# A change to a kernel

A Trainium2 kernel in raw Bass. Each change is traced through the code before it is run; then its result is given, and at the end why.

## The inputs

From the reference program:

~~~python
D_MODEL = 1024
BATCH = 1
SEQ = 128
DEPTH = 2
DEC_BATCH = 1
DEC_SEQ = 512
PAST_LEN = 128
GRID_W = 64
ROPE_THETA = 10000.0
EPS = 1e-6
Q_BLOCK = 128
N_BRANCH = 4
BRANCH_W = D_MODEL // 4
GDN_HEADS = 4
GDN_DK = BRANCH_W // GDN_HEADS
GDN_DV = BRANCH_W // GDN_HEADS
GDN_CHUNK = 64
CONV_K = 5
DIFF_HEADS = 4
DIFF_DV = BRANCH_W // DIFF_HEADS
DIFF_DQK = DIFF_DV // 2
SGU_GROUPS = 4
SGU_DIM = BRANCH_W // SGU_GROUPS
SPATIAL_CHUNK = 128
GQA_HEADS = 4
GQA_KV_HEADS = 2
GQA_DH = BRANCH_W // GQA_HEADS
N_GROUPS = 4
EXPERTS_PER_GROUP = 4
N_EXPERTS = N_GROUPS * EXPERTS_PER_GROUP
TOP_K_INNER = 2
D_EXPERT = D_MODEL // 4
IN_COLS = sum(IN_WIDTHS)
kernel_name = 'hybrid_diffusion_prefix_trunk'
~~~

The reference program's inputs, by name, type and shape:

~~~text
x_prompt: float32 [1, 128, 1024]
x_sample: float32 [1, 512, 1024]
state_gdn: float32 [1, 2, 2, 4, 64, 64]
cache_diff_k: float32 [1, 2, 128, 4, 64]
cache_diff_v: float32 [1, 2, 128, 4, 64]
cache_gqa_k: float32 [1, 2, 128, 2, 64]
cache_gqa_v: float32 [1, 2, 128, 2, 64]
c: float32 [1, 1024]
c_ctx: float32 [1024]
ada_w: float32 [2, 1024, 6144]
ada_b: float32 [2, 6144]
norm1: float32 [2, 1024]
norm2: float32 [2, 1024]
w_in: float32 [2, 1024, 6928]
gdn_conv: float32 [2, 5, 768]
gdn_a_log: float32 [2, 2, 4]
gdn_dt_bias: float32 [2, 2, 4]
gdn_norm: float32 [2, 64]
diff_lambda: float32 [2, 4, 32]
diff_norm: float32 [2, 64]
sgu_norm: float32 [2, 256]
sgu_ws: float32 [2, 4, 128, 128]
sgu_b: float32 [2, 4, 128]
gqa_qnorm: float32 [2, 64]
gqa_knorm: float32 [2, 64]
w_branch: float32 [2, 4, 256, 1024]
w_out: float32 [2, 1024, 1024]
moe_wg: float32 [2, 1024, 4]
moe_bg: float32 [2, 4]
moe_we: float32 [2, 1024, 16]
moe_be: float32 [2, 16]
moe_w1: float32 [2, 16, 1024, 256]
moe_w3: float32 [2, 16, 1024, 256]
moe_w2: float32 [2, 16, 256, 1024]
final_norm: float32 [1024]
~~~

## The kernel

This version passes the check below. Parts that the changes do not touch are left out, as marked.

~~~python
import math
from contextlib import ExitStack
import numpy as np
import concourse.bass as bass
from concourse import mybir
F32 = mybir.dt.float32
I32 = mybir.dt.int32
ALU = mybir.AluOpType
ACT = mybir.ActivationFunctionType
AX = mybir.AxisListType
P = 128
D = 1024
KD = D // P
# ... lines 14 to 16 left out
NT = T // P
EPS = 1e-6
GRID_W = 64
H = 4
DK = 64
NQKV = 6
CONV = 5
CONV_IN = CTX + LAT + 4 * (CONV // 2)
CONV_OUT = CONV_IN - 2 * (CONV // 2)
QKV_COLS = NQKV * P
TOK_COLS = 2064
GATE_COL = QKV_COLS + TOK_COLS
C_GATE, C_AB, C_QB, C_KB, C_VB, C_U, C_V, C_QD, C_KD, C_VD = 0, 256, 272, 528, 784, 1040, 1296, 1552, 1808, 1936
NE, NG, EPG, FE = 16, 4, 4, 256
HS = 64
HU = 36
MT = HU // 2
NS = 6
VISITS = HU // NS
# ... lines 36 to 42 stand in the diff
    i = np.arange(P)
    lower = (i[:, None] >= i[None, :])
    upper = (i[:, None] <= i[None, :])
    parts, at, where = [], 0, {}
    def put(name, a):
        nonlocal at
        a = np.asarray(a, np.float32).reshape(P, -1)
        where[name] = (at, a.shape[1])
        at += a.shape[1]
        parts.append(a)
    put("ident", np.eye(P))
    put("ones", np.ones((P, P)))
    put("blockones", (i[:, None] // DK) == (i[None, :] // DK))
    put("tri0", upper)
    put("tri1", lower)
    put("neg0", np.where(upper, 0, MASKED))
    put("neg1", np.where(lower, 0, MASKED))
    put("before", i[:, None] < i[None, :])
    masks = []
    for s in LEVELS:
        pair = (i[:, None] // (2 * s)) == (i[None, :] // (2 * s))
# ... lines 64 to 69 stand in the diff
        nf = d // 4
        inv = (np.float32(10000.0) ** (-np.arange(nf, dtype=np.float32) / np.float32(nf))).astype(np.float32)
        ar, ac = row[:, None] * inv[None, :], col[:, None] * inv[None, :]
        c = np.concatenate([np.cos(ar), np.cos(ar), np.cos(ac), np.cos(ac)], 1)
        s = np.concatenate([-np.sin(ar), np.sin(ar), -np.sin(ac), np.sin(ac)], 1)
        put("cos_" + name, c.reshape(NT - 1, P, d).transpose(1, 0, 2))
        put("sin_" + name, s.reshape(NT - 1, P, d).transpose(1, 0, 2))
    put("first", np.tile(4.0 - np.arange(4), (P, 1)))
    put("tile_no", np.tile(np.arange(HU), (P, 1)))
    put("steps", np.tile(HS * np.arange(MAXT), (P, 1)))
# ... lines 80 to 87 left out
MODB = XT + KD * T
PTOK = MODB + 4 * D
MERGED = PTOK
OT = PTOK + NT * D
QPRE = PTOK + NT * TOK_COLS
OALL = QPRE + NQKV * CONV_IN
RING = OALL + NT * D
# ... lines 95 to 97 left out
class Own:
    def __init__(self, eng, sem):
        self.eng, self.sem, self.n = eng, sem, {}
    def tell(self, ins, sem):
        self.n[sem.name] = self.n.get(sem.name, 0) + 1
        ins.then_inc(sem, 1)
        self.eng.wait_ge(sem, self.n[sem.name])
    def link(self, ins):
        self.tell(ins, self.sem)
    def send(self, ins, sem):
        self.n[sem.name] = self.n.get(sem.name, 0) + 1
        ins.then_inc(sem, 1)
    def settle(self, sem):
        self.eng.wait_ge(sem, self.n[sem.name])
def build(nc, a, outs, where):
    ctx = ExitStack()
    ds = bass.ds
    with ctx:
# ... lines 116 to 128 left out
        psum = ctx.enter_context(nc.psum_tensor("psum", [P, 8, 512], F32))
# ... lines 130 to 135 left out
        def c_(name):
            at, w = where[name]
            return consts[:, at:at + w]
        def ar(at, *shape):
            n = int(np.prod(shape))
            v = arena[:, at:at + n]
            if len(shape) == 2:
                v = v.rearrange("p (a b) -> p a b", b=shape[1])
            elif len(shape) == 3:
                v = v.rearrange("p (a b c) -> p a b c", b=shape[1], c=shape[2])
            return v
# ... lines 147 to 154 left out
        def bank(i, n=1):
            return psum[:, i:i + n, :].rearrange("p a b -> p (a b)")
        ident, ones = c_("ident"), c_("ones")
# ... lines 158 to 166 left out
        Q = {n: ctx.enter_context(nc.semaphore(n)) for n in "scat g0 g1 f0 f1 f2 f3 wa0 wa1 wa2 wa3 wa4 wa5 wb0 wb1 wb2 wb3 wb4 wb5".split()}
# ... lines 168 to 176 left out
        def bc(v, shape, axis):
            return v.unsqueeze(axis).broadcast_to([P, *shape])
# ... lines 179 to 182 left out
        rows = ar(PTOK + NT * D, 6, 256)
# ... lines 184 to 195 left out
        def load_ada_half(sp, S, layer, n):
# ... lines 197 to 199 left out
            src = a["ada_w"][ds(layer, 1), kh * 512:(kh + 1) * 512, i * D:(i + 1) * D]
            sp.dma_start(ada_ring[n % 3], src.rearrange("a (k p) n -> p (a k) n", p=P)).then_inc(S[f"aw{n % 3}"], 16)
# ... lines 202 to 211 left out
        def ada_row(own, S, i, where_of):
            b, c0 = where_of(i)
            add = nc.vector.tensor_tensor(rows[:, i, :], psum[:, b, c0:c0 + 256], ada_b[:, i, :], ALU.add)
# ... lines 215 to 220 left out
        def store_ada(sp, S, layer):
            sp.wait_ge(S["row_done"], 6)
            for c in range(4):
                for st in range(2):
                    sp.dma_start(mod_rows[ds(layer, 1), st, :].rearrange("a (i c j) -> c a i j", i=6, c=4)[c],
                                 rows[CT * c + st:CT * c + st + 1, :, :]).then_inc(S["stored_mod"], 16)
# ... lines 227 to 276 left out
                act.dma_start(h[:, 1:NT, :], a["x_sample"][0].rearrange("(t p) d -> p t d", p=P)).then_inc(S0["loaded"], 16)
                act.dma_start(consts[:, :], a["consts"]).then_inc(S0["loaded"], 16)
                act.dma_start(ids[:, :], a["ids"]).then_inc(S0["loaded"], 16)
                act.wait_ge(S0["loaded"], 64)
# ... lines 281 to 287 stand in the diff
                        "vss")
        M = sems("merge", "lg0 lg1 lg2 h_in wo g1 wa0 wa1 own_a own_v own_p tr_ps tr_done sig up_ps prod sum "
                          "out_ps gprod")
        R = sems("route", "modb own_a own_v std xm xt_ps xt_done w_in lg_ps e_in e_out e2_in e2_out assign "
                          "rank_ps slots stored aw0 aw1 aw2 rows_in mod_ps row_done stored_mod")
        X = sems("exp", "f1 ids_in own_v st0 st1 xt_ps xt_done h_ps sig hdn "
                        "ht_ps ht_done y_ps y_v g2 fused")
        def modulate_tiles(eng_v, own, S, tmp, A_, B_, want=None):
            for t in range(NT):
# ... lines 297 to 301 left out
                own.tell(nc.vector.tensor_tensor(tmp[:, t % 2, :], tmp[:, t % 2, :], B_[:, st, :], ALU.add), S["xm"])
        GW = 256
# ... lines 304 to 310 left out
        def load_gate_weights(sp, sem, chunk):
            at = GATE_COL + chunk * GW
# ... lines 313 to 330 left out
        def gate_filler(pe, S, bank_of):
            issued = [0]
            def fill(n):
                for _ in range(min(n, GITEMS * KD - issued[0])):
                    i, k = issued[0] // KD, issued[0] % KD
                    c, part = i // PER_CHUNK, i % PER_CHUNK
                    if k == 0:
                        if part == 0 and c >= 2:
                            pe.wait_ge(S[f"gw{c % 2}"], 16 * (c // 2))
                        before = [j for j in range(i) if bank_of(j) == bank_of(i)]
                        if before:
                            pe.wait_ge(S["gl_done"], before[-1] + 1)
                    f, half = (part // 2) * P, (part % 2) * HT
                    ins = nc.tensor.matmul(psum[:, bank_of(i), 0:HT], gw[c % 2][:, k, f:f + P],
                                           gate_xt[:, k, half:half + HT], start=(k == 0), stop=(k == KD - 1))
                    if k == KD - 1:
                        ins.then_inc(S["gl_ps"], 1)
                    issued[0] += 1
            return fill
        def gate_evacuator(act, own, S, bank_of):
            copied = [0]
            def evac(n):
                n = min(n, GITEMS)
                for i in range(copied[0], n):
                    act.wait_ge(S["gl_ps"], i + 1)
                    if i >= 3:
                        act.wait_ge(S[f"gs{i % 3}"], 16 * (i // 3))
                    own.send(nc.scalar.activation(gout[:, i % 3, :], psum[:, bank_of(i), 0:HT], ACT.Copy), S["gl_done"])
                copied[0] = max(copied[0], n)
# ... lines 360 to 371 left out
        def load_modb(sp, sem, scale, shift):
            for j, (st, at) in enumerate(((0, scale), (1, scale), (0, shift), (1, shift))):
                sp.dma_start(modb[:, j, :], row_of(l, st, at * D)).then_inc(sem, 16)
        with nc.Block() as block:
# ... lines 376 to 402 left out
            def evacuate(i, copy):
                n, kind, x0, x1, x2 = items[i]
                src = psum[:, 4 + i % 4, :]
# ... lines 406 to 411 left out
            def _(pe):
# ... lines 413 to 420 left out
                def project(i):
                    n, kind, x0, x1, x2 = items[i]
# ... lines 423 to 459 left out
            def _(v):
# ... lines 461 to 468 left out
                for i in range(1, len(items), 2):
                    v.wait_ge(N1["proj_ps"], i + 1)
                    own.send(evacuate(i, lambda o, x: nc.vector.tensor_copy(o, x)), N1["evac_v"])
        qkv = ar(MODB, NQKV, CONV_OUT)
        o_all = ar(OALL, NT, D)
        g0 = RING
        kvtok = ar(g0, NT, 512)
        dtm = ar(g0 + 2560, 2, H, P)
        mm_ = ar(g0 + 3584, 2, H, P)
# ... lines 478 to 485 stand in the diff
        S_ = ar(g0 + 11264, 4, P)
        sig = ar(TMP, 2, CONV_OUT)
        convw = ar(TMP + 1300, CONV, NQKV)
# ... lines 489 to 494 left out
        gcols = sm(300, NT, 16)
        gbk = sm(380, NT, 16)
# ... lines 497 to 501 left out
        def pos(t):
            return 0 if t == 0 else 2 * (CONV // 2) + t * P
        def tiles_of(step):
# ... lines 505 to 518 stand in the diff
                clear(sp, "norm1")
                for k in range(CONV):
                    sp.dma_start(convw[:, k, :], a["gdn_conv"][ds(l, 1), k, :].rearrange("a (c p) -> p (a c)", p=P),
                                 allow_slow_non_contiguous=True).then_inc(G["conv_in"], 16)
                for dst, src in ((dtb, a["gdn_dt_bias"][ds(l, 1)].rearrange("a d h -> (a d h)")),
                                 (alog, a["gdn_a_log"][ds(l, 1)].rearrange("a d h -> (a d h)")),
                                 (gng, a["gdn_norm"][ds(l, 1)].rearrange("a d -> (a d)"))):
                    sp.dma_start(dst, src.partition_broadcast(P)).then_inc(G["tiny_in"], 16)
                move_gates(sp, G, 0, range(16))
                sp.wait_ge(G["s_new"], 8)
                for hf in range(2):
                    for d in range(2):
                        blocks = S_[hf * DK:(hf + 1) * DK, 2 * d:2 * d + 2, hf * DK:(hf + 1) * DK]
                        sp.dma_start(outs["state"][0, ds(l, 1), d, hf::2].rearrange("a c k v -> k (a c) v"), blocks)\
                          .then_inc(G["s_out"], 16)
                sp.wait_ge(G["s_out"], 64)
                for hf in range(2):
                    for d in range(2):
                        blocks = S_[hf * DK:(hf + 1) * DK, 2 * d:2 * d + 2, hf * DK:(hf + 1) * DK]
                        sp.dma_start(blocks, a["state_gdn"][0, ds(l, 1), d, hf::2].rearrange("a c k v -> k (a c) v"))\
                          .then_inc(G["s_in"], 16)
                sp.wait_ge(G["s_in"], 64)
# ... lines 541 to 543 left out
            def _(pe):
                fill = gate_filler(pe, G, gdn_gate_bank)
# ... lines 546 to 557 left out
                for t in range(NT):
                    if t >= 2:
                        pe.wait_ge(G["tr_done"], t - 1)
                    for c in range(4):
                        ins = nc.tensor.transpose(psum[:, 4 + t % 2, c * P:(c + 1) * P],
                                                  qkv[:, 2 + c, pos(t):pos(t) + P], ident)
                    ins.then_inc(G["tr_ps"], 1)
                    if t in (1, 3):
                        fill(KD)
                pe.wait_ge(G["la"], 1)
                for t in range(NT):
                    for d in range(2):
                        nc.tensor.matmul(psum[:, 0, t * 16 + 4 * d:t * 16 + 4 * d + 4], c_(f"tri{d}"),
                                         la[:, t, 4 * d:4 * d + 4], start=True, stop=True)
                    ins = nc.tensor.matmul(psum[:, 0, t * 16 + 8:t * 16 + 16], ones, la[:, t, :], start=True, stop=True)
# ... lines 573 to 579 stand in the diff
                            o = slice(hh * P, (hh + 1) * P)
                            ins = nc.tensor.matmul(psum[:, 4 + d, o],
                                                   la[:, t, 4 * d + hh:4 * d + hh + 1].broadcast_to([P, P]),
# ... lines 583 to 590 stand in the diff
                            pe.wait_ge(G["xt_new"], 2 * nl * step)
                        for d, t in enumerate(tiles):
                            for hh in range(H):
                                base, c = (hh % 2) * DK, hh // 2
                                kt = qkv[base:base + DK, 2 + c, pos(t):pos(t) + P]
                                other = qkv[base:base + DK, col + c, pos(t):pos(t) + P]
                                ins = nc.tensor.matmul(psum[:, first + hh % 2, (2 * d + c) * P:(2 * d + c + 1) * P],
# ... lines 598 to 625 stand in the diff
                                    nc.tensor.matmul(psum[:, 2 + d, o:o + DK], Xt[:, d, hh, :],
                                                     half(T_[:, d, hh, :], s, d), start=True, stop=True)
                                o += 256
                                ins = nc.tensor.matmul(psum[:, 2 + d, o:o + DK], T_[:, d, hh, :],
                                                       half(Xt[:, d, hh, :], s, 1 - d), start=True, stop=True)
                            ins.then_inc(G["u_ps"], 1)
                        fill(FILL_U)
                    pe.wait_ge(G["zero"], 1)
                    if step == 1:
                        pe.wait_ge(G["s_in"], 64)
                    for d, t in enumerate(tiles):
                        pe.wait_ge(G["xt_new"], (step * nl + nl - 1) * 2 + d + 1)
                        for c in range(2):
                            nc.tensor.matmul(psum[:, d, c * P:(c + 1) * P], qkv[:, 2 + c, pos(t):pos(t) + P],
# ... lines 640 to 643 left out
                        ins.then_inc(G["ksqs_ps"], 1)
                    fill(FILL_S)
                    for d, t in enumerate(tiles):
                        pe.wait_ge(G["r_new"], 2 * step + d + 1)
# ... lines 648 to 650 left out
                        ins.then_inc(G["y_ps"], 1)
                    fill(FILL_Y)
                    for d, t in enumerate(tiles):
                        pe.wait_ge(G["y_done"], 2 * step + d + 1)
                        pe.wait_ge(G["kd"], 2 * step + d + 1)
                        if step < NT - 1:
                            pe.wait_ge(G["gsub"], H * (2 * step + d + 3))
# ... lines 658 to 660 left out
                        ins.then_inc(G["st_ps"], 1)
# ... lines 662 to 664 left out
                        ins.then_inc(G["my_ps"], 1)
                fill(GITEMS * KD)
            @block.scalar
            def _(act):
                own = Own(act, G["own_a"])
                evac = gate_evacuator(act, own, G, gdn_gate_bank)
# ... lines 671 to 678 left out
                for c in range(4):
# ... lines 680 to 682 left out
                    own.tell(nc.scalar.activation(sig[:, c % 2, :], qkv[:, c, :], ACT.Square), G["sq"])
# ... lines 684 to 687 left out
                    evac(9 + c)
                act.wait_ge(G["ab_abs"], 1)
                own.link(nc.scalar.activation(abe, abx, ACT.Exp))
                own.tell(nc.scalar.activation(abe, abe, ACT.Ln, bias=one_col), G["ab_exp"])
                for t in range(NT):
                    act.wait_ge(G["tr_ps"], t + 1)
                    own.tell(nc.scalar.activation(kvtok[:, t, :], psum[:, 4 + t % 2, :], ACT.Copy), G["tr_done"])
                    evac(13 + t // 2)
                act.wait_ge(G["gcols"], 1)
# ... lines 697 to 718 stand in the diff
                        own.send(nc.scalar.activation(y_[:, d, :], psum[:, 2 + d, 0:256], ACT.Copy), G["y_done"])
                    evac(FILL_PRE + FILL_STEP * (step + 1) // KD)
                evac(GITEMS)
                act.wait_ge(G["oreduced"], 1)
# ... lines 723 to 725 left out
            def _(v):
# ... lines 727 to 731 left out
                own.tell(vec.memset(o_all[:, :, 0:256], 0.0), G["zero"])
                for c in range(NQKV):
                    own.link(vec.tensor_scalar(qkv[:, c, :], qpre[:, c, 0:CONV_OUT], conv_w(c, 0), None, ALU.mult))
                    for k in range(1, CONV):
                        ins = vec.scalar_tensor_tensor(qkv[:, c, :], qpre[:, c, k:k + CONV_OUT], conv_w(c, k),
                                                       qkv[:, c, :], ALU.mult, ALU.add)
                        (own.link if k < CONV - 1 else lambda x: own.tell(x, G["conv"]))(ins)
                own.link(vec.tensor_copy(ab, ptok[:, :, C_AB:C_AB + 16]))
                own.link(vec.tensor_tensor(ab[:, :, 0:8], ab[:, :, 0:8], bc(dtb, [NT, 8], 1), ALU.add))
                own.tell(vec.scalar_tensor_tensor(abx, ab, -1.0, ab, ALU.mult, ALU.min), G["ab_abs"])
                v.wait_ge(G["sqrt"], 1)
                for c in range(4):
                    v.wait_ge(G["sqrt"], c + 1)
                    own.link(vec.reciprocal(sig[:, c % 2, :], sig[:, c % 2, :]))
                    own.tell(vec.tensor_tensor(qkv[:, c, :], qkv[:, c, :], sig[:, c % 2, :], ALU.mult), G["qkn"])
                v.wait_ge(G["ab_exp"], 1)
                own.link(vec.scalar_tensor_tensor(la, ab[:, :, 0:8], 0.0, abe[:, :, 0:8], ALU.max, ALU.add))
                own.link(vec.tensor_tensor(la, la, bc(alog, [NT, 8], 1), ALU.mult))
                own.tell(vec.tensor_scalar(la, la, -1.0, None, ALU.mult), G["la"])
                own.link(vec.scalar_tensor_tensor(abx[:, :, 8:16], ab[:, :, 8:16], 0.0, abe[:, :, 8:16],
                                                  ALU.min, ALU.subtract))
# ... lines 753 to 761 stand in the diff
                        for hh in range(H):
                            own.send(vec.scalar_tensor_tensor(
# ... lines 764 to 771 stand in the diff
                    v.wait_ge(G["kk_ps"], step + 1)
                    for d in range(2):
                        own.send(vec.tensor_tensor(heads(bt[:, d]), prod(0, d), heads(dtm[:, d]), ALU.mult), G["bt"])
# ... lines 775 to 793 stand in the diff
                                         G["x_new"])
                            x = halves(Xt[:, d], s, 1 - d)
                            own.send(vec.tensor_tensor(x, x, blocks(psum[:, 2 + d, 256:512], s), ALU.subtract),
                                     G["xt_new"])
                    hd = lambda x: x.rearrange("p (a b) -> p a b", a=H)
                    for d, t in enumerate(tiles):
                        v.wait_ge(G["ksqs_ps"], 2 * step + d + 1)
                        egb = bc(eg[:, t, 4 * d:4 * d + 4], [H, DK], 2)
                        own.link(vec.tensor_tensor(hd(r_[:, d, :]), hd(psum[:, d, 0:256]), egb, ALU.mult))
                        own.send(vec.tensor_tensor(r_[:, d, :], kvtok[:, t, 256:512], r_[:, d, :], ALU.subtract),
                                 G["r_new"])
                    for d, t in enumerate(tiles):
                        egb = bc(eg[:, t, 4 * d:4 * d + 4], [H, DK], 2)
                        own.link(vec.tensor_tensor(hd(oq[:, d, :]), hd(psum[:, d, 256:512]), egb, ALU.mult))
                    for d, t in enumerate(tiles):
                        v.wait_ge(G["st_ps"], 2 * step + d + 1)
                        if step == 1 and d == 0:
                            v.wait_ge(G["s_in"], 64)
                        for c in range(2):
                            for hf in range(2):
                                q = slice(hf * DK, (hf + 1) * DK)
                                hh = 8 + 4 * d + 2 * c + hf
# ... lines 816 to 819 left out
                    for d, t in enumerate(tiles):
                        v.wait_ge(G["my_ps"], 2 * step + d + 1)
# ... lines 822 to 825 left out
                v.wait_ge(G["osum"], 1)
                own.tell(vec.tensor_reduce(oss, otmp.rearrange("p t (h d) -> p (t h) d", h=H), AX.X, ALU.add),
                         G["oreduced"])
                v.wait_ge(G["ostd"], 1)
                own.link(vec.reciprocal(oss, oss))
                for t in range(NT):
                    own.link(vec.tensor_tensor(oA(t), oA(t), bc(oss[:, t * H:(t + 1) * H], [H, DK], 2), ALU.mult))
                    own.link(vec.tensor_tensor(oA(t), oA(t), bc(gng, [H, DK], 1), ALU.mult))
# ... lines 834 to 837 left out
            @block.gpsimd
            def _(g):
                own = Own(g, G["own_p"])
# ... lines 841 to 849 stand in the diff
                        if step:
                            g.wait_ge(G["st_ps"], 2 * (step - 1) + d + 1)
                        own.send(nc.gpsimd.tensor_tensor(
                            kd_[:, d, :].rearrange("p (a b) -> p a b", a=H),
                            kvtok[:, t, 0:256].rearrange("p (a b) -> p a b", a=H),
                            bc(ekd[:, t, 4 * d:4 * d + 4], [H, DK], 2), ALU.mult), G["kd"])
                    for s in range(nl):
                        for d in range(2):
                            if s == 0:
# ... lines 859 to 868 stand in the diff
        qk = ar(g0, 7, QK_COLS)
        vcb, vcd = ar(g0 + 5376, 256), ar(g0 + 5632, 128)
        kcb, kcd = ar(g0 + 5760, 256), ar(g0 + 6016, 128)
        E2 = [ar(g0 + 6144, 2, 640), ar(TMP, 2, 640)]
        PT = [ar(g0 + 7424, 5, P), ar(TMP + 1280, 5, P)]
        ws = ar(g0 + 8064, H, P)
        wsT = ar(g0 + 8576, H, P)
        vn = ar(g0 + 9088, NT, 256)
        qdn = ar(g0 + 10368, NT, 384)
        rt1 = ar(MODB, NT, 512)
        rt2 = ar(MODB + 2560, 512)
        cb, sb_ = (c_(f"{x}_b").rearrange("p (t d) -> p t d", d=32) for x in ("cos", "sin"))
        cd, sd = (c_(f"{x}_d").rearrange("p (t d) -> p t d", d=64) for x in ("cos", "sin"))
# ... lines 882 to 903 left out
        with nc.Block() as block:
            @block.sync
            def _(sp):
                clear(sp, "gdn")
                for dst, src in ((qg, a["gqa_qnorm"]), (kg, a["gqa_knorm"]), (dng, a["diff_norm"]), (sgn, a["sgu_norm"])):
                    sp.dma_start(dst, src[ds(l, 1)].rearrange("a d -> (a d)").partition_broadcast(P)).then_inc(B["in_b"], 16)
# ... lines 910 to 915 left out
                for dst, src in ((kcb, a["cache_diff_k"]), (vcb, a["cache_diff_v"]), (kcd, a["cache_gqa_k"]),
                                 (vcd, a["cache_gqa_v"])):
                    sp.dma_start(dst, src[0, ds(l, 1)].rearrange("a s h d -> (a s) (h d)")).then_inc(B["in_ws"], 16)
                for dst, src in ((outs["dk"], ptok[:, 0, C_KB:C_KB + 256]), (outs["dv"], ptok[:, 0, C_VB:C_VB + 256]),
                                 (outs["gv"], ptok[:, 0, C_VD:C_VD + 128])):
                    sp.dma_start(dst[0, ds(l, 1)].rearrange("a s h d -> (a s) (h d)"), src).then_inc(B["ctx_out"], 16)
# ... lines 922 to 929 left out
            def _(pe):
                tr = nc.tensor.transpose
                fill = gate_filler(pe, B, att_gate_bank)
# ... lines 933 to 966 left out
                def scores(i):
                    for n in units_of[i]:
# ... lines 969 to 971 left out
                        if j < H:
                            hh = 2 * j + u
                            chunk, kchunk, base, w = hh // 4, 4 + hh // 4, 32 * (hh % 4), 32
                        else:
                            g = j - H
                            chunk, kchunk, base, w = 2 + g % 2, 6, DK * (g // 2), DK
# ... lines 978 to 997 left out
                def values(i):
# ... lines 999 to 1001 left out
                    if i:
                        pe.wait_ge(B["o_done"], i)
# ... lines 1004 to 1027 left out
            def _(act):
                own = Own(act, B["own_a"])
                evac = gate_evacuator(act, own, B, att_gate_bank)
# ... lines 1031 to 1081 left out
            def _(v):
# ... lines 1083 to 1126 left out
                def combine(i):
# ... lines 1128 to 1130 left out
                    if i >= 2:
                        v.wait_ge(B["o_done"], i - 1)
# ... lines 1133 to 1141 left out
                def outputs(i):
                    t, j = att_items[i]
                    v.wait_ge(B["o_ps"], i + 1)
                    at = (256 + j * DK) if j < H else (768 + (j - H) * DK)
# ... lines 1146 to 1202 left out
        with nc.Block() as block:
            @block.sync
            def _(sp):
                clear(sp, "att")
                for i in range(2 * H):
# ... lines 1208 to 1214 left out
                    at = n * KD + c * 4
# ... lines 1216 to 1373 left out
                    nc.tensor.matmul(o, c_("before"), assign[:, t, :], start=(t == 0), stop=True)
# ... lines 1375 to 1509 left out
        with nc.Block() as block:
            @block.sync
            def _(sp):
# ... lines 1513 to 1519 left out
                sp.wait_ge(X["y_ps"], MT)
# ... lines 1521 to 1523 left out
            def _(g):
# ... lines 1525 to 1534 left out
                def load_down(u):
                    if u >= NS:
                        g.wait_ge(X["y_ps"], (u - NS) // 2 + 1)
# ... lines 1538 to 1571 left out
            def _(pe):
# ... lines 1573 to 1600 left out
                def down(j):
# ... lines 1602 to 1615 left out
                    ins.then_inc(X["y_ps"], 1)
# ... lines 1617 to 1627 left out
            def _(act):
                def evac_x(j):
# ... lines 1630 to 1632 left out
                    nc.scalar.activation(xgT[:, j % 2, :], bank(0, 2), ACT.Copy).then_inc(X["xt_done"], 1)
                evac_x(0)
                for j in range(MT + 1):
# ... lines 1636 to 1642 left out
                    if j < MT:
                        act.wait_ge(X["ht_ps"], j + 1)
                        if j >= 1:
                            act.wait_ge(X["y_ps"], j)
                        nc.scalar.activation(hT, psum[:, 2 + j % 2, 0:256], ACT.Copy)\
                            .then_inc(X["ht_done"], 1)
                    if j >= 1:
                        act.wait_ge(X["y_v"], j)
                        for hf in range(2):
                            at = unit_of(2 * (j - 1) + hf) * HS
                            act.dma_start(y_rows[at:at + HS, :], yv[hf * HS:(hf + 1) * HS, (j - 1) % 2, :])\
                               .then_inc(stX[(j - 1) % 2], 16)
                for t in range(NT):
                    f1 = fin[2 * (t % 4)]
                    act.wait_ge(fX[t % 4], 32 * (t // 4 + 1))
                    nc.scalar.activation(f1, f1, ACT.Copy, scale=wtop[:, t, 0:1]).then_inc(X["f1"], 1)
            @block.vector
            def _(v):
                vec = nc.vector
                def store_y(j):
                    v.wait_ge(X["y_ps"], j + 1)
# ... lines 1664 to 1687 left out
        F = sems("fin", "gain own_a own_v std done out")
# ... lines 1689 to 1691 left out
        with nc.Block() as block:
            @block.sync
            def _(sp):
                sp.dma_start(fgain, a["final_norm"].partition_broadcast(P)).then_inc(F["gain"], 16)
                for t in range(NT):
                    sp.wait_ge(F["done"], t + 1)
# ... lines 1698 to 1729 left out
    given.update(consts=table, layer_consts=layer, ids=ids)
# ... lines 1731 to 1737 left out
~~~

## The check

Each version is built for the chip and then run in the instruction-level simulator with its race detector on. The run must end, and the outputs must be finite and agree with the reference within bounds. A version can fail by a data race, a semaphore race, a deadlock, NaN or inf, wrong values, a read of memory that it has not written, or a refusal by the build. The simulator fills memory that was never written with NaN and refuses most reads of bytes that still belong to an earlier tile.

## Change 1, to the kernel above

~~~diff
--- before.py
+++ after.py
@@ -36,7 +36,9 @@
 PASSES = NS // 2
 MAXT = T // HS
 CT = 32
-LEVELS = [1, 2, 4, 8, 16, 32, 64]
+LEVELS = [16, 32, 64]
+BW = 16
+NB = P // BW
 MASKED = -1e30
 BIG = 1e30
 def constants():
@@ -64,6 +66,7 @@
         row_hi, col_hi = (i[:, None] // s) % 2, (i[None, :] // s) % 2
         masks += [pair & (row_hi == 0) & (col_hi == 1), pair & (row_hi == 1) & (col_hi == 0)]
     put("levels", np.stack(masks, 1))
+    put("diag", (i[:, None] // BW) == (i[None, :] // BW))
     tok = np.arange(LAT)
     row, col = (tok // GRID_W).astype(np.float32), (tok % GRID_W).astype(np.float32)
     for name, d in (("b", 32), ("d", 64)):
@@ -281,7 +284,7 @@
         N1 = sems("norm1", "h_out gate_w modb w0 w1 w2 own_a own_v std xm xt_ps xt_done proj_ps evac_a evac_v")
         G = sems("gdn", "gl_ps gl_done gw0 gw1 gs0 gs1 gs2 conv_in tiny_in own_a own_v own_p conv sig silu sq ssq sqrt qkn tr_ps tr_done ab_abs "
                         "ab_exp la gcol_ps gcols gexps g_ps kk_ps kq_ps gsub dt bt mm bs t_ps t_done u_ps x_new xt_new "
-                        "ksqs_ps r_new y_ps y_done my_ps o_done kd st_ps s_new s_in s_out zero osum oreduced "
+                        "xt0 x0_ps x0 g16_ps kk16_ps kk16 e16_in e16_out d16 lb_ps x16 picks ksqs_ps r_new y_ps y_done my_ps o_done kd st_ps s_new s_in s_out zero osum oreduced "
                         "ostd osig ofin")
         B = sems("att", "gl_ps gl_done gw0 gw1 gs0 gs1 gs2 in_b in_ws own_a own_v own_p sq rstd_in rstd qd_ready roped tr_ps tr_done ctx_out sc_ps "
                         "mx e comb rl pt_ps pt_done o_ps o_done wt_ps wt_done vn z_ps z_done lam_e lam ssd sstd "
@@ -478,8 +481,16 @@
         bt = ar(g0 + 4608, 2, H, P)
         bs = ar(g0 + 5632, 2, H, P)
         X_ = ar(g0 + 6656, 2, H, P)
-        Xt = ar(g0 + 7680, 2, H, P)
+        Xts = [ar(g0 + 7680, 2, H, P), ar(QPRE, 2, H, P)]
         T_ = ar(g0 + 8704, 2, H, P)
+        NTH = NT * H
+        D16 = ar(QPRE, BW, 2, NTH)
+        kk16 = ar(QPRE + 640, BW, NTH)
+        kkt = ar(QPRE + 960, H, P)
+        X16 = [ar(QPRE + 1472 + d * 320, BW, NTH) for d in range(2)]
+        xd = ar(QPRE + 2112, BW, NTH)
+        gg = ar(QPRE + 2432, 2, 2 * NTH)
+        eye16 = ar(QPRE + 2512, BW)
         r_ = ar(g0 + 9728, 2, 256)
         y_ = ar(g0 + 10240, 2, 256)
         kd_ = ar(g0 + 10752, 2, 256)
@@ -505,14 +516,32 @@
             return (0, 0) if step == 0 else (step, NT - step)
         conv_w = lambda c, k: convw[:, k, c:c + 1]
         gdn_gate_bank = lambda i: 6 + i % 2
-        FILL_PRE, FILL_KK, FILL_T, FILL_U, FILL_S, FILL_Y = 15, 3, 2, 1, 2, 2
-        FILL_STEP = FILL_KK + FILL_T + (len(LEVELS) - 1) * (FILL_T + FILL_U) + FILL_S + FILL_Y
+        FILL_PRE, FILL_KK, FILL_X, FILL_T, FILL_U, FILL_S, FILL_Y = 18, 4, 3, 2, 2, 2, 3
+        FILL_STEP = FILL_KK + FILL_X + len(LEVELS) * (FILL_T + FILL_U) + FILL_S + FILL_Y
         def half(x, s, which):
             return x.rearrange("p (b w c) -> p b w c", w=2, c=LEVELS[s])[:, :, which, :]
         def halves(x, s, which):
             return x.rearrange("p h (b w c) -> p h b w c", w=2, c=LEVELS[s])[:, :, :, which, :]
         def blocks(x, s):
             return x.rearrange("p (h b c) -> p h b c", h=H, c=LEVELS[s])
+        nl = len(LEVELS)
+        same_block = c_("diag")
+        picks = ar(g0 + 6656, BW, P)
+        row_of_block = lambda r: picks[:, r, :]
+        lb_at, lb_last, b, at = {}, {}, 0, 0
+        for q in range(BW - 1):
+            n = (BW - 1 - q) * NTH
+            if at + n > 512:
+                b, at = b + 1, 0
+            lb_at[q], lb_last[b], at = (b, at), q, at + n
+        LBB = b + 1
+        def lb(q):
+            b, at = lb_at[q]
+            n = BW - 1 - q
+            return psum[:, b, at:at + n * NTH].rearrange("p (i b) -> p i b", b=NTH)
+        def later(d, q):
+            r = q if d == 0 else BW - 1 - q
+            return r, (slice(r + 1, BW) if d == 0 else slice(0, r))
         with nc.Block() as block:
             @block.sync
             def _(sp):
@@ -573,7 +602,6 @@
                 ins.then_inc(G["gcol_ps"], 1)
                 pe.wait_ge(G["tr_done"], NT)
                 pe.wait_ge(G["gcols"], 1)
-                nl = len(LEVELS)
                 def decay_rows(step):
                     for d, t in enumerate(tiles_of(step)):
                         for hh in range(H):
@@ -583,8 +611,38 @@
                                                    c_(f"tri{d}"), start=True, stop=True)
                         ins.then_inc(G["g_ps"], 1)
                 decay_rows(0)
+                for t in range(NT):
+                    if t >= 2:
+                        pe.wait_ge(G["kk16"], t - 1)
+                    half_ = 2 * (t % 2)
+                    for hh in range(H):
+                        base, c = (hh % 2) * DK, hh // 2
+                        kt = qkv[base:base + DK, 2 + c, pos(t):pos(t) + P]
+                        ins = nc.tensor.matmul(psum[:, half_ + hh % 2, c * P:(c + 1) * P],
+                                               kt, kt, start=True, stop=True)
+                    ins.then_inc(G["kk16_ps"], 1)
+                pe.wait_ge(G["picks"], 1)
+                pe.wait_ge(G["gsub"], 2 * H)
+                for r in range(BW):
+                    ins = nc.tensor.matmul(psum[:, 4 + r // 12, (r % 12) * 2 * NTH:(r % 12 + 1) * 2 * NTH],
+                                           row_of_block(r), gg[:, 0, :], start=True, stop=True)
+                ins.then_inc(G["g16_ps"], 1)
+                fill(2 * KD)
+                pe.wait_ge(G["d16"], 1)
+                for d in range(2):
+                    for q in range(BW - 1):
+                        if d and lb_at[q][1] == 0:
+                            pe.wait_ge(G["x16"], lb_last[lb_at[q][0]] + 1)
+                        r, rows = later(d, q)
+                        ins = nc.tensor.matmul(lb(q), row_of_block(r), D16[:, rows, d, :], start=True, stop=True)
+                        if q == lb_last[lb_at[q][0]]:
+                            ins.then_inc(G["lb_ps"], 1)
+                    if d == 0:
+                        fill(KD)
+                pe.wait_ge(G["x16"], 2 * (BW - 1))
                 for step in range(NT):
                     tiles = tiles_of(step)
+                    Xt = Xts[step % 2]
                     for S_free, first, col in (("s_new", 0, 2), ("o_done", 2, 0)):
                         if step:
                             pe.wait_ge(G[S_free], (8 if first == 0 else 2) * step)
@@ -598,28 +656,33 @@
                                                        kt, other, start=True, stop=True)
                         ins.then_inc(G["kk_ps"] if first == 0 else G["kq_ps"], 1)
                     fill(FILL_KK)
+                    pe.wait_ge(G["bt"], 2 * step + 2)
+                    for d in range(2):
+                        pe.wait_ge(G["xt0"], 2 * step + d + 1)
+                        for hh in range(H):
+                            ins = nc.tensor.transpose(psum[:, d, hh * P:(hh + 1) * P], Xt[:, d, hh, :], ident)
+                        ins.then_inc(G["x0_ps"], 1)
+                    fill(FILL_X)
                     for s in range(nl):
                         for d in range(2):
-                            n = (step * nl + s) * 2 + d
-                            pe.wait_ge(G["bs"], n + 1)
+                            pe.wait_ge(G["bs"], (step * nl + s) * 2 + d + 1)
                             if s == 0:
-                                pe.wait_ge(G["bt"], 2 * step + 2)
-                            if s:
+                                pe.wait_ge(G["x0"], 2 * step + d + 1)
+                            else:
                                 pe.wait_ge(G["x_new"], (step * (nl - 1) + s - 1) * 2 + d + 1)
                             for hh in range(H):
-                                rhs = ident if s == 0 else X_[:, d, hh, :]
-                                ins = nc.tensor.matmul(psum[:, d, hh * P:(hh + 1) * P], bs[:, d, hh, :], rhs,
-                                                       start=True, stop=True)
+                                ins = nc.tensor.matmul(psum[:, d, hh * P:(hh + 1) * P], bs[:, d, hh, :],
+                                                       X_[:, d, hh, :], start=True, stop=True)
                             ins.then_inc(G["t_ps"], 1)
-                        if s == 2 and step < NT - 1:
+                        if s == 0 and step < NT - 1:
                             decay_rows(step + 1)
                         fill(FILL_T)
                         if s == 0:
                             pe.wait_ge(G["mm"], 2 * step + 2)
-                            continue
                         for d in range(2):
-                            pe.wait_ge(G["xt_new"], (step * nl + s - 1) * 2 + d + 1)
-                            pe.wait_ge(G["t_done"], (step * (nl - 1) + s - 1) * 2 + d + 1)
+                            if s:
+                                pe.wait_ge(G["xt_new"], (step * nl + s - 1) * 2 + d + 1)
+                            pe.wait_ge(G["t_done"], (step * nl + s) * 2 + d + 1)
                             for hh in range(H):
                                 o = hh * DK
                                 if s < nl - 1:
@@ -697,22 +760,36 @@
                 own.link(nc.scalar.activation(eg, gcols[:, :, 0:8], ACT.Exp))
                 own.link(nc.scalar.activation(ekd[:, :, 0:8], gbk[:, :, 8:16], ACT.Exp))
                 own.tell(nc.scalar.activation(ekd[:, :, 8:16], gcols[:, :, 8:16], ACT.Exp), G["gexps"])
-                nl = len(LEVELS)
                 def decays(step):
                     for d in range(2):
                         act.wait_ge(G["gsub"], H * (2 * step + d + 1))
                         own.send(nc.scalar.activation(dtm[:, d], dtm[:, d], ACT.Exp), G["dt"])
                 decays(0)
+                act.wait_ge(G["e16_in"], 1)
+                own.send(nc.scalar.activation(D16.rearrange("p i d b -> p (i d b)"), D16.rearrange("p i d b -> p (i d b)"),
+                                              ACT.Exp), G["e16_out"])
+                act.wait_ge(G["lb_ps"], 1)
+                evac(17)
+                act.wait_ge(G["lb_ps"], LBB + 1)
+                evac(18)
                 for step in range(NT):
-                    for s in range(1, nl):
+                    done = FILL_PRE * KD + FILL_STEP * step + FILL_KK
+                    for d in range(2):
+                        act.wait_ge(G["x0_ps"], 2 * step + d + 1)
+                        own.send(nc.scalar.activation(X_[:, d].rearrange("p a b -> p (a b)"), psum[:, d, :],
+                                                      ACT.Copy), G["x0"])
+                    evac(done // KD)
+                    done += FILL_X
+                    for s in range(nl):
                         for d in range(2):
                             act.wait_ge(G["t_ps"], (step * nl + s) * 2 + d + 1)
-                            if s >= 2:
-                                act.wait_ge(G["u_ps"], (step * (nl - 1) + s - 2) * 2 + d + 1)
+                            if s >= 1:
+                                act.wait_ge(G["u_ps"], (step * nl + s - 1) * 2 + d + 1)
                             own.send(nc.scalar.activation(T_[:, d].rearrange("p a b -> p (a b)"), psum[:, d, :],
                                                           ACT.Copy), G["t_done"])
-                        evac(FILL_PRE + (FILL_STEP * step + FILL_KK + FILL_T + s * (FILL_T + FILL_U)) // KD)
-                        if s == 4 and step < NT - 1:
+                        evac(done // KD)
+                        done += FILL_T + FILL_U
+                        if s == 1 and step < NT - 1:
                             decays(step + 1)
                     for d in range(2):
                         act.wait_ge(G["y_ps"], 2 * step + d + 1)
@@ -753,9 +830,11 @@
                 v.wait_ge(G["gcol_ps"], 1)
                 own.link(vec.tensor_copy(gcols, psum[:, 0, 0:NT * 16].rearrange("p (t x) -> p t x", t=NT)))
                 own.link(vec.tensor_tensor(gbk[:, :, 0:8], gcols[:, :, 0:8], abx[:, :, 8:16], ALU.subtract))
+                for n, src in ((0, gcols), (1, gbk)):
+                    own.link(vec.tensor_copy(gg[:, n, :].rearrange("p (d t h) -> p d t h", d=2, t=NT),
+                                             src[:, :, 0:8].rearrange("p t (d h) -> p d t h", d=2)))
                 own.tell(vec.tensor_tensor(gbk[:, :, 8:16], gcols[:, :, 8:16], gbk[:, :, 0:8], ALU.subtract), G["gcols"])
                 v.wait_ge(G["gexps"], 1)
-                nl = len(LEVELS)
                 def decay_exponents(step):
                     for d, t in enumerate(tiles_of(step)):
                         v.wait_ge(G["g_ps"], 2 * step + d + 1)
@@ -764,8 +843,40 @@
                                 dtm[:, d, hh, :], psum[:, 4 + d, hh * P:(hh + 1) * P],
                                 gbk[:, t, 4 * d + hh:4 * d + hh + 1], c_(f"neg{d}"), ALU.subtract, ALU.add), G["gsub"])
                 decay_exponents(0)
+                for t in range(NT):
+                    v.wait_ge(G["kk16_ps"], t + 1)
+                    pair = psum[:, 2 * (t % 2):2 * (t % 2) + 2, 0:2 * P].rearrange("p r (c i) -> p r c i", c=2)
+                    own.tell(vec.tensor_tensor(kkt.rearrange("p (c r) i -> p r c i", r=2), pair,
+                                               same_block.unsqueeze(1).unsqueeze(1).broadcast_to([P, 2, 2, P]), ALU.mult),
+                             G["kk16"])
+                    own.link(vec.tensor_reduce(kk16[:, :, t * H:(t + 1) * H].rearrange("p i h -> p h i"),
+                                               kkt.rearrange("p h (b i) -> p h i b", b=NB), AX.X, ALU.add))
+                v.wait_ge(G["g16_ps"], 1)
+                flat = lambda r0, r1: D16[:, r0:r1].rearrange("p i d b -> p i (d b)")
+                own.link(vec.tensor_tensor(flat(0, 12), psum[:, 4, 0:24 * NTH].rearrange("p (i b) -> p i b", i=12),
+                                           bc(gg[:, 1, :], [12, 2 * NTH], 1), ALU.subtract))
+                own.link(vec.tensor_tensor(flat(12, 16), psum[:, 5, 0:8 * NTH].rearrange("p (i b) -> p i b", i=4),
+                                           bc(gg[:, 1, :], [4, 2 * NTH], 1), ALU.subtract))
+                d_all = D16.rearrange("p i d b -> p (i d b)")
+                own.tell(vec.tensor_scalar(d_all, d_all, 0.0, None, ALU.min), G["e16_in"])
+                own.link(vec.tensor_reduce(eye16, ident.rearrange("p (b i) -> p i b", b=NB), AX.X, ALU.add))
+                for d in range(2):
+                    own.link(vec.tensor_copy(X16[d], bc(eye16, [BW, NTH], 2)))
+                v.wait_ge(G["e16_out"], 1)
+                for d in range(2):
+                    ins = vec.tensor_tensor(D16[:, :, d, :], D16[:, :, d, :], kk16, ALU.mult)
+                    own.link(ins) if d == 0 else own.tell(ins, G["d16"])
+                for d in range(2):
+                    for q in range(BW - 1):
+                        r, rows = later(d, q)
+                        n = BW - 1 - q
+                        v.wait_ge(G["lb_ps"], LBB * d + lb_at[q][0] + 1)
+                        own.link(vec.tensor_tensor(xd[:, 0:n, :], lb(q), bc(X16[d][:, r, :], [n, NTH], 1), ALU.mult))
+                        own.tell(vec.tensor_tensor(X16[d][:, rows, :], X16[d][:, rows, :], xd[:, 0:n, :], ALU.subtract),
+                                 G["x16"])
                 for step in range(NT):
                     tiles = tiles_of(step)
+                    Xt = Xts[step % 2]
                     heads = lambda x: x.rearrange("p (c r) i -> p r c i", r=2)
                     prod = lambda b, d: psum[:, b:b + 2, 2 * d * P:2 * (d + 1) * P].rearrange("p r (c i) -> p r c i", c=2)
                     v.wait_ge(G["dt"], 2 * step + 2)
@@ -775,19 +886,14 @@
                     v.wait_ge(G["kq_ps"], step + 1)
                     for d in range(2):
                         own.send(vec.tensor_tensor(heads(mm_[:, d]), prod(2, d), heads(dtm[:, d]), ALU.mult), G["mm"])
-                    idb = bc(ident, [H, P], 1)
                     for s in range(nl):
-                        if s == 3 and step < NT - 1:
+                        if s == 1 and step < NT - 1:
                             own.settle(G["mm"])
                             decay_exponents(step + 1)
                         for d in range(2):
+                            v.wait_ge(G["u_ps"], (step * nl + s) * 2 + d + 1)
                             if s == 0:
-                                v.wait_ge(G["t_ps"], (step * nl) * 2 + d + 1)
-                                own.send(vec.tensor_tensor(X_[:, d], idb, psum[:, d, :].rearrange(
-                                    "p (a b) -> p a b", a=H), ALU.subtract), G["x_new"])
-                                own.send(vec.tensor_tensor(Xt[:, d], idb, bs[:, d], ALU.subtract), G["xt_new"])
-                                continue
-                            v.wait_ge(G["u_ps"], (step * (nl - 1) + s - 1) * 2 + d + 1)
+                                v.wait_ge(G["xt0"], 2 * step + d + 1)
                             if s < nl - 1:
                                 x = halves(X_[:, d], s, d)
                                 own.send(vec.tensor_tensor(x, x, blocks(psum[:, 2 + d, 0:256], s), ALU.subtract),
@@ -841,9 +947,21 @@
                 for c in range(NQKV):
                     g.wait_ge(G["sig"], c + 1)
                     own.tell(nc.gpsimd.tensor_tensor(qkv[:, c, :], qkv[:, c, :], sig[:, c % 2, :], ALU.mult), G["silu"])
-                nl = len(LEVELS)
+                own.send(nc.gpsimd.tensor_copy(picks.rearrange("p r (b c) -> p r b c", b=NB),
+                                               ident.rearrange("p (b r) -> p r b", b=NB).unsqueeze(3)
+                                                   .broadcast_to([P, BW, NB, BW])), G["picks"])
                 g.wait_ge(G["tr_done"], NT)
                 g.wait_ge(G["gexps"], 1)
+                def spread(step):
+                    for d, t in enumerate(tiles_of(step)):
+                        own.send(nc.gpsimd.tensor_tensor(
+                            Xts[step % 2][:, d].rearrange("p h (b i) -> p h b i", b=NB),
+                            X16[d][:, :, t * H:(t + 1) * H].rearrange("p i h -> p h i").unsqueeze(2)
+                                .broadcast_to([P, H, NB, BW]),
+                            same_block.rearrange("p (b i) -> p b i", b=NB).unsqueeze(1).broadcast_to([P, H, NB, BW]),
+                            ALU.mult), G["xt0"])
+                g.wait_ge(G["x16"], 2 * (BW - 1))
+                spread(0)
                 for step in range(NT):
                     tiles = tiles_of(step)
                     for d, t in enumerate(tiles):
@@ -859,10 +977,12 @@
                                 g.wait_ge(G["bt"], 2 * step + d + 1)
                             else:
                                 g.wait_ge(G["t_ps"], (step * nl + s - 1) * 2 + d + 1)
-                                if s == 1:
-                                    g.wait_ge(G["xt_new"], (step * nl) * 2 + d + 1)
                             own.send(nc.gpsimd.tensor_tensor(bs[:, d], bt[:, d], bc(levels[:, s, d, :], [H, P], 1),
                                                              ALU.mult), G["bs"])
+                    if step < NT - 1:
+                        if step >= 1:
+                            g.wait_ge(G["y_ps"], 2 * step)
+                        spread(step + 1)
                 g.wait_ge(G["o_done"], 2 * NT)
                 own.tell(nc.gpsimd.tensor_tensor(otmp, o_all[:, :, 0:256], o_all[:, :, 0:256], ALU.mult), G["osum"])
         QK_COLS = T + P
~~~

### Trace

1. Hunks in order.
 - `LEVELS = [16, 32, 64]`, `BW = 16`, `NB = 8`; new constant `diag`.
 - Twelve new semaphores in G, `xt0` through `picks`.
 - `Xts` pair; scratch `D16 kk16 kkt X16 xd gg eye16` on QPRE.
 - New FILL numbers; `picks`, `lb_at`, `lb_last`, `LBB`, `lb`, `later`.
 - PE: kk16 in banks 0-3, g16 in 4-5, lb in 0 up, x0 transposes in 0-1, shifted level counts.
 - ACT: Exp of D16, X_ copy, new evac points. Vector: gg, kk16, D16, elimination. GpSimd: picks, `spread`, one wait removed.

2. Scratch. CONV_IN is 640+8=648, so QPRE holds 6*648=3888 words. D16 is 0-640, kk16 640-960, kkt 960-1472, X16 1472-2112, xd 2112-2432 (needs 300 at most), gg 2432-2512, eye16 2512-2528. It fits. Conv reads of qpre on Vector are linked before any of these writes.

3. Does `Xts[1]` (0-1024) trample D16, kk16 and kkt? It is first written by `spread(1)`, after `g.wait_ge(G["x16"], 2 * (BW - 1))`. The 30th x16 follows the last lb matmul that reads D16. X16 starts at 1472 and survives.

4. `picks` covers g0+6656 to 8704, hence X_ and `Xts[0]`. `spread(0)` waits for x16=30. ACT writes X_ after `x0_ps`, later in PE order than every read of picks. No clash.

5. lb layout: n is 300, 280, 260, 240, 220, 200, 180, 160, 140, 120, 100, 80, 60, 40, 20. Banks: q0 | q1 | q2,q3 (500) | q4,q5 (420) | q6-q8 (480) | q9-q14 (420). LBB=6, banks 0-5; the gate items keep 6-7. g16 puts 12*40=480 columns in bank 4 and 160 in bank 5.

6. Bank reuse before the steps. kk16 at t=2 waits kk16>=1, which completes the read of banks 0-1. g16 waits gsub>=8, all of `decay_exponents(0)`. lb waits `d16`, which follows on Vector the linked reads of kk16 and g16. For d=1, bank 0 waits x16>=1, bank 4 waits x16>=9, bank 5 waits x16>=15: each is `lb_last+1`, after Vector's last read there. Vector waits `LBB*d+bank+1`, raised by the bank's last matmul. Matmuls complete in program order, as the Trainium skill's TensorE page states, so that covers the whole bank. Each is a single start=True matmul, so cleared written bits cost nothing.

7. Values. `picks[p,r,m]` is 1 where p=16*block(m)+r, so a matmul gives row r of m's block. D16 is G_i - gbk_p, the form of dtm's exponent. Does `ALU.min` with 0 change a used entry? For later i the decay sum falls and log beta is at most 0, so the value is already nonpositive; the clamp only bounds unused entries. Multiplied by kk16 it is the L coefficient from source p to target i. X16 starts as the identity (`eye16`), and `X16[rows] -= L[rows,r]*X16[r]` is forward substitution; d=1 has r=15 down to 1, rows 0 to r-1, length 15-q. `spread` yields the transposed inverse in diagonal blocks, which is Xt. PE transposes it for X_. Levels 16, 32, 64 then complete it, with `half` taking LEVELS[s].

8. Operands. Spread, the kk product and the picks copy have three free dims, like the old `heads`. GpSimd operands are all SBUF. Vector instructions take one PSUM input each; PSUM writes come only from PE. gg is linked before `gcols`, for which PE waits. kk16, eye16 and X16 writes are linked before their reads.

9. Counts in the steps. u_ps, t_done and xt_new are now 3 pairs a step, x_new 2 pairs. PE at step 0, s=1, d=0 waits x_new>=1; at step 4, s=2, d=1 x_new>=(8+1)*2+2=20, the total of 5*4. Vector's last u_ps wait is (12+2)*2+2=30 of 30. T_ at s=0 is free because ACT passed the previous y_ps.

10. Banks 0-1 in a step: kk is read for bt, and PE waits bt>=2*step+2 before x0; ACT's `x0` precedes the first t; t_done precedes the next t. Banks 2-3: mm is waited before u at s=0, and xt_new before later u's.

11. `decay_rows(step+1)` moves to s=0. Banks 4-5 held the state products; PE waited s_new>=8*step and o_done>=2*step at the kk and kq products of this step. Vector overwrites dtm after `own.settle(G["mm"])`. ACT's `decays` at s=1 needs gsub, which needs u_ps of s=0 and g_ps, both already supplied by PE. No cycle.

12. The removed GpSimd wait on xt_new protected bs against Vector's `idb - bs`, which is deleted. PE's reads remain covered by t_ps. `spread(step+1)` waits y_ps>=2*step, so the Xts half used in step-1 has its last PE reader finished; at step 3 that is 6. Vector's own in-place updates precede y through xt_new.

13. Can the filler block? Pre items: 15+2+1=18, equal to FILL_PRE. Item 17 needs gl_done>=16; ACT reaches `evac(17)` at lb_ps>=1, before PE's `fill(KD)`. `evac(18)` follows at lb_ps>=7. FILL_STEP is 4+3+12+2+3=24. In step 0 items begin at matmuls 144, 152, 160; item 20 at s=2 needs gl_done>=19, and ACT has `evac(155//8=19)` at s=1.

14. Step-0 end: `evac(21)` copies items 18-20; item 19 waits gs1>=96, the store of item 16. SP has done `range(16)` and then waits s_new>=8. Is that a cycle? y_done is sent before this evac, and PE reaches 168 matmuls with gl_done 19 only, so st_ps and s_new come without ACT. SP then goes on; no cycle. Old code evacuated only 18 items there, so this is a new stall.

15. Item 20 opens a new chunk if PER_CHUNK is 4 (GW=256, two halves), so PE waits gw1>=32 in step 0. Chunk 5 reuses chunk 3's buffer, whose last item is 15, inside `range(16)`. The load's exact place in `move_gates` is left out: if tied to item 15 it is available, if to item 16 PE would hang. The printed lines do not show the latter.

16. Later steps add at most three items, keeping the phase of step 13; the final fill and `evac(GITEMS)` close any rest. The shape of `levels` and the total of semaphores are in part unseen.

17. Weighing: no race, count or value error is found. The riskiest new access is `Xts[1]` over D16, closed by `g.wait_ge(G["x16"], 2 * (BW - 1))`; the remaining hazard is a hang through the unseen weight load of step 15. The forecast is a pass.

Verdict before the run: it passes the check (chance of passing: 80 in 100).

### Result

The version passed the check. It also gave the right result on a Trainium2 chip.

## Why change 1 passed

A near version failed with a data race:

~~~text
PsumBankConflict: PSUM bank conflict (core 0): DVE READ(psum) and the earlier PE WRITE(psum) both use PSUM bank 0, partitions 0-31, and nothing orders them: the earlier instruction is PE instruction #706 and engine DVE is only synchronized with PE instructions through #703.
Prior Instruction I-1463 :  PE Matmult out=[dt.float32@psum_set+384:[[4096, 128], [1, 128]]] in=[dt.float32@arena_set+7184:[[43264, 64], [1, 128]], dt.float32@arena_set+7184:[[43264, 64], [1, 128]]] start_tensor_calc=True stop_tensor_calc=True tile_size=(64, 128) tile_position=(0, 0) 
[cut]
~~~

From that version to this one (the hunks that bear on the fault; 5 others are left out):

~~~diff
--- before.py
+++ after.py
@@ -614,26 +615,27 @@
                     if t >= 2:
                         pe.wait_ge(G["kk16"], t - 1)
+                    half_ = 2 * (t % 2)
                     for hh in range(H):
                         base, c = (hh % 2) * DK, hh // 2
                         kt = qkv[base:base + DK, 2 + c, pos(t):pos(t) + P]
-                        ins = nc.tensor.matmul(psum[:, hh % 2, (2 * (t % 2) + c) * P:(2 * (t % 2) + c + 1) * P],
+                        ins = nc.tensor.matmul(psum[:, half_ + hh % 2, c * P:(c + 1) * P],
                                                kt, kt, start=True, stop=True)
                     ins.then_inc(G["kk16_ps"], 1)
-                    if t == 1:
-                        pe.wait_ge(G["picks"], 1)
-                        for r in range(BW):
-                            ins = nc.tensor.matmul(psum[:, 2 + r // 12, (r % 12) * 2 * NTH:(r % 12 + 1) * 2 * NTH],
-                                                   row_of_block(r), gg[:, 0, :], start=True, stop=True)
-                        ins.then_inc(G["g16_ps"], 1)
+                pe.wait_ge(G["picks"], 1)
+                pe.wait_ge(G["gsub"], 2 * H)
+                for r in range(BW):
+                    ins = nc.tensor.matmul(psum[:, 4 + r // 12, (r % 12) * 2 * NTH:(r % 12 + 1) * 2 * NTH],
+                                           row_of_block(r), gg[:, 0, :], start=True, stop=True)
+                ins.then_inc(G["g16_ps"], 1)
                 fill(2 * KD)
                 pe.wait_ge(G["d16"], 1)
-                pe.wait_ge(G["gsub"], 2 * H)
                 for d in range(2):
                     for q in range(BW - 1):
-                        if d:
-                            pe.wait_ge(G["x16"], q + 1)
+                        if d and lb_at[q][1] == 0:
+                            pe.wait_ge(G["x16"], lb_last[lb_at[q][0]] + 1)
                         r, rows = later(d, q)
-                        nc.tensor.matmul(lb(q), row_of_block(r), D16[:, rows, d, :], start=True, stop=True)\
-                            .then_inc(G["lb_ps"], 1)
+                        ins = nc.tensor.matmul(lb(q), row_of_block(r), D16[:, rows, d, :], start=True, stop=True)
+                        if q == lb_last[lb_at[q][0]]:
+                            ins.then_inc(G["lb_ps"], 1)
                     if d == 0:
                         fill(KD)
@@ -844,5 +846,5 @@
                 for t in range(NT):
                     v.wait_ge(G["kk16_ps"], t + 1)
-                    pair = psum[:, 0:2, 2 * (t % 2) * P:2 * (t % 2 + 1) * P].rearrange("p r (c i) -> p r c i", c=2)
+                    pair = psum[:, 2 * (t % 2):2 * (t % 2) + 2, 0:2 * P].rearrange("p r (c i) -> p r c i", c=2)
                     own.tell(vec.tensor_tensor(kkt.rearrange("p (c r) i -> p r c i", r=2), pair,
                                                same_block.unsqueeze(1).unsqueeze(1).broadcast_to([P, 2, 2, P]), ALU.mult),
~~~

The easiest place to break is PSUM bank sharing in the new pre-step work. Tiles 0 and 1 of the kk products are issued with no wait between them. The near version put both in banks 0-1, only in different columns. Its message fits exactly: PE #703 is tile 0's fourth matmul, and #706 is tile 1's `hh`=2, with offset (2+1)*128 = 384 in bank 0. The DVE read is likely tile 0's `pair`, ordered only through #703.

Here `half_ = 2 * (t % 2)` sends odd tiles to banks 2-3, and `pair` reads the same banks. Tile 2 then returns to banks 0-1 only after `pe.wait_ge(G["kk16"], t - 1)`, which is the end of tile 0's multiply.

The elimination follows the same rule. `lb_ps` rises only at a bank's last matmul, and the d=1 writes wait for `x16` at `lb_last[lb_at[q][0]] + 1`. The row picks go to banks 4-5 after `gsub` reaches 8.

The rule is that two engines may not use one bank and quadrant unordered, even in different columns. It comes from the message and from the Trainium skill's PSUM page, which reports a collision error on trn2. The near version's effect on a chip is not run; this version gave the right result there.

The trace in hindsight. The forecast was right. Step 6 decided it, with the bank map of step 5: the recounted d=1 waits are 1, 2, 4, 6, 9 and 15 for banks 0 to 5. It did not spell out that tiles 0 and 1 need separate banks, though step 1 lists banks 0-3. Step 14 is false in "`evac(21)` copies items 18-20": `evac(19)` at s=1 has already copied item 18, so items 19 and 20 remain. Its wait of 96 on `gs1` and its conclusion stand. Step 11's "Banks 4-5 held the state products" rested on left-out lines, as did step 15's chunk load. The pass settles the possible hang of step 15 and shows no semaphore shortage, step 16's open point.

To carry over. When a change double-buffers or packs small matmul results in PSUM while another engine reads them, check that unordered writes and reads fall in different banks, since different columns of one bank and quadrant still conflict. Where several results share a bank, check that the reader waits for the bank's last write and the next writer for its last read.
